# A change to a kernel

A Trainium2 kernel in raw Bass. Each change is traced through the code before it is run; then its result is given, and at the end why.

## The inputs

From the reference program:

~~~python
D_MODEL = 1024
BATCH = 1
SEQ = 256
DEPTH = 1
M_HEADS = 4
M_HEAD_DIM = 128
M_WIDTH = M_HEADS * M_HEAD_DIM
M_CONV = 4
M_CHUNK = 64
A_HEADS = 8
A_HEAD_DIM = 64
A_WIDTH = A_HEADS * A_HEAD_DIM
MOBA_BLOCK = 256
MOBA_TOPK = 3
Q_BLOCK = 64
ROPE_THETA = 10000.0
D_FF = ((8 * D_MODEL + 3 * 256 - 1) // (3 * 256)) * 256
N_MOD = 6
IN_SPLITS = (M_WIDTH, M_WIDTH, M_WIDTH, M_WIDTH, M_HEADS, M_HEADS, A_WIDTH, A_WIDTH, A_WIDTH, D_MODEL, D_MODEL)
D_IN = 4 * M_WIDTH + 2 * M_HEADS + 3 * A_WIDTH + 2 * D_MODEL
F_GATE_OFFSET = 4 * M_WIDTH + M_HEADS
RMS_EPS = 1e-6
POOL_WINDOWS = (2, 4, 8, 16)
N_POOL_GROUPS = len(POOL_WINDOWS)
POOL_GROUP_DIM = D_MODEL // 8
POOL_WIDTH = N_POOL_GROUPS * POOL_GROUP_DIM
SSD_WIDTH = D_MODEL
SSD_HEAD_DIM = 64
SSD_HEADS = SSD_WIDTH // SSD_HEAD_DIM
SSD_GROUPS = 2
HEADS_PER_GROUP = SSD_HEADS // SSD_GROUPS
SSD_STATE = 128
SSD_CONV = 4
SSD_CHUNK = 128
CONV_DIM = SSD_WIDTH + 2 * SSD_GROUPS * SSD_STATE
PEER_HEADS = 8
D_KEY = 256
def setup_inputs(seed=0):
    out = dict(first_inputs(seed))
    for name, value in second_inputs(seed + 1).items():
        if name != "x":
            out[name + "_2"] = value
    return out
def setup_inputs(seed=0):
    import zlib
    import numpy as np
    out = dict(_drawn_inputs(seed))
    spreads = {}
    factors = {'ada_b': 2.704,
     'norm1_g': 8.0,
     'norm2_g': 7.099,
     'conv_b': 64.0,
     'm_norm_g': 8.0,
     'norm_mix_2': 6.003,
     'norm_ffn_2': 22.064,
     'pool_b_2': 8.0,
     'pool_scale_2': 3.61,
     'conv_b_2': 21.836,
     'd_skip_2': 200.0,
     'ssd_norm_2': 36.118,
     'norm_final_2': 25.711}
    for name, (base, spread) in spreads.items():
        noise = np.random.default_rng([zlib.crc32(name.encode()), seed]).standard_normal(out[name].shape)
        drawn = base * np.exp(spread * noise) if base else spread * noise
        out[name] = jnp.asarray(drawn.astype(out[name].dtype))
    for name, factor in factors.items():
        out[name] = (out[name] * factor).astype(out[name].dtype)
    return out
~~~

## The kernel

This version passes the check below. Parts that the changes do not touch are left out, as marked.

~~~python
from contextlib import ExitStack, contextmanager
import concourse.bass as bass
from concourse import mybir
F32 = mybir.dt.float32
F32R = mybir.dt.float32r
F16 = mybir.dt.float16
I32 = mybir.dt.int32
U32 = mybir.dt.uint32
ALU = mybir.AluOpType
ACT = mybir.ActivationFunctionType
AX = mybir.AxisListType
P = 128
T = 256
NT = T // P
D = 1024
KC = D // P
MH, MD = 4, 128
# ... lines 18 to 21 left out
SH, SP = 16, 64
SG = 2
POOLS = (2, 4, 8, 16)
NPOOL = len(POOLS)
XBC = 12
# ... lines 27 to 51 left out
SLOTS = 4
HALF = 512
RING_A = (("tok_v", 4), ("gates", 1), ("mixers", 40), ("ssq2", 1), ("gate", 22),
          ("ssq_both", 1), ("win2_pool", 4), ("win2_z", 8), ("ssd_decay", 16), ("x_scale", 1), ("ssq_ssd", 1), ("ssq_ffn", 1), ("query", 16),
          ("experts", 128))
RING_D = (("ssq1", 1), ("tok_qk", 4), ("qk", 8), ("attn_scores", 8), ("m_decay", 4), ("gate_cols", 1), ("m_scores", 4),
          ("m_out", 4), ("ymT", 4), ("proj", 16), ("wout", 8), ("up", 22), ("down", 4), ("dt", 1), ("xbc", 12), ("dt_cols", 1),
          ("xs_tok", 4), ("pool", 4), ("cb", 2), ("ssd", 8), ("wout2", 4), ("scores", 16), ("picksT", 4))
BANKS = 4
# ... lines 61 to 75 left out
A_AT, D_AT = starts(RING_A), starts(RING_D)
# ... lines 77 to 84 left out
class Count:
# ... lines 86 to 88 left out
    def value(self, back=0):
        return self.n - back if self.loop is None else self.loop + (self.n - back)
@contextmanager
def repeat(eng, times, per):
    before = {c: c.n for c in per}
    with eng.Fori(0, times) as i:
        for c, k in per.items():
            c.loop = i * k
        yield i
    for c, k in per.items():
        assert c.n - before[c] == k, (c.n - before[c], k)
        c.loop, c.n = None, before[c] + k * times
class Own:
    def __init__(self, eng, sem):
        self.eng, self.sem, self.count = eng, sem, Count()
# ... lines 104 to 131 left out
def two_mixers_program(nc, x, c, c_2, pos, cols_in, bias_tok, pool_w, keys, ada, ada2, gates, tok, feat, proj,
                       wout, gateup, down, dt, win2, wout2, query, expert_down, expert_up, out):
    with ExitStack() as ctx:
        def sb(name, shape, dt=F32):
            return ctx.enter_context(nc.sbuf_tensor(name, shape, dt))
        sems = {}
        def sem(name):
            if name not in sems:
                sems[name] = ctx.enter_context(nc.semaphore(name))
            return sems[name]
        psA = ctx.enter_context(nc.psum_tensor("psA", [P, BANKS, 512], F32))
# ... lines 143 to 148 left out
        RAW, HI, LO, X_AT, M_AT, H_AT, ARENA = 0, 4096, 6144, 8192, 10240, 12288, 16384
        raw = at_place("raw", RAW, SLOTS * 1024)
        w_hi = at_place("w_hi", HI, SLOTS * HALF, F32R)
        w_lo = at_place("w_lo", LO, SLOTS * HALF, F32R)
        xT = at_place("xT", X_AT, KC * T)[:, :].rearrange("p (k t) -> p k t", t=T)
        mT = at_place("mT", M_AT, KC * T)[:, :].rearrange("p (k t) -> p k t", t=T)
# ... lines 155 to 158 left out
        ident = sb("ident", [P, P])
# ... lines 160 to 236 left out
        after = ADA_SLOTS * D + 2 * D
# ... lines 238 to 240 left out
        xbcT = part(arena, at, XBC, T)
# ... lines 242 to 255 left out
        PADDED = T + 16
        pool_a = part(arena, at, NPOOL, PADDED)
        at += NPOOL * PADDED
        pool_b = part(arena, at, NPOOL, PADDED)
        at += NPOOL * PADDED
        inv_t = part(arena, at, 2, T)
# ... lines 262 to 270 left out
        LOW_ROWS = 32
        u_hi, u_lo = [at_place(n, M_AT + k * 1024, 1024, F32R)[:, :].rearrange("p (k t) -> p k t", t=T)
                      for k, n in enumerate(("u_hi", "u_lo"))]
        U = arena[:, :].rearrange("p (e t) -> p e t", t=T)
# ... lines 275 to 280 stand in the diff
        nmx = part(small, 32, 16)
        sums = part(small, 48, 16)
        rsums = part(small, 64, 16)
        m_stat = part(small, 80, 5, NT * MH)
        s_cols = part(small, 128, 2, NT, SH)
        a_col = part(small, 192, 2)
        both_w = part(small, 208, KC, 2)
        roots = part(small, 224, 2, NT)
        inverses = part(small, 228, 2, NT)
# ... lines 290 to 292 left out
        rinv = sb("rinv", [P, T])
# ... lines 294 to 323 left out
        def col(name, j=0, n=1, parts=P):
            a, w = COLS[name]
            assert j + n <= w
            return cols[0:parts, a + j:a + j + n]
        def sel(h, heads):
            return ident[0:heads, h:h + 1].broadcast_to([heads, P])
        raw_full = [sem(f"raw_full{s}") for s in range(SLOTS)]
        ada_full = [sem(f"ada_full{s}") for s in range(2 * KC)]
        raw_first_full = [sem(f"raw_first_full{s}") for s in range(SLOTS)]
        hi_ready, lo_ready, half_used, ada_used = sem("hi_ready"), sem("lo_ready"), sem("half_used"), sem("ada_used")
# ... lines 334 to 337 left out
        def _(sp):
            sp.dma_start(c_one, c[:, :]).then_inc(sem("c_in"), 16)
# ... lines 340 to 384 left out
            for u in range(Z_N):
# ... lines 386 to 388 left out
                if u == 12:
                    sp.dma_start(c_row[:, 1, :], c_2.broadcast_to([P, D])).then_inc(sem("c_in"), 16)
# ... lines 391 to 417 left out
            sp.wait_ge(d_drained, D_AT["down"] + 4)
            sp.dma_start(pool_wt, pool_w[:, :, :]).then_inc(sem("pool_w_in"), 16)
            sp.dma_start(keysT, keys[:, :, :]).then_inc(sem("keys_in"), 16)
# ... lines 421 to 425 left out
                    load_ada(ada2[u // 2 + 40])
            stream(lambda u: expert_down[u], 128)
            stream(lambda u: expert_up[:, u, :], 128 - LAST_EXPERTS)
# ... lines 429 to 436 stand in the diff
        def _(pool):
            own = Own(pool, sem("pool_own"))
            own(nc.gpsimd.memset(ident[:, :], 0.0))
            own(nc.gpsimd.affine_select(out=ident[:, :], in_=ident[:, :], compare_op=ALU.not_equal, fill=1.0,
# ... lines 441 to 448 left out
            halves = Count()
            def lower_weights(n_units):
                for _ in range(2 * n_units):
                    n = halves.n
                    halves.n += 1
                    pool.wait_ge(hi_ready, halves.value())
                    s = n % SLOTS
                    nc.gpsimd.tensor_tensor(w_lo[:, s * HALF:(s + 1) * HALF], raw_half(n),
                                            w_hi[:, s * HALF:(s + 1) * HALF].bitcast(F32),
                                            ALU.subtract).then_inc(lo_ready, 1)
# ... lines 459 to 463 left out
            for first, n in ((0, DVE_FIRST), (DVE_LAST, MIX_FIRST + 2 - DVE_LAST),
                             (MIX_FIRST + 2, UNITS - DVE_LOWERS - MIX_FIRST - 2)):
                halves.n = 2 * first
                if first == MIX_FIRST + 2:
                    sum_heads()
                elif first:
                    pool.wait_ge(lo_ready, halves.n)
                peeled = n % 4 if first else n % 4 + 2 * SLOTS
                lower_weights(peeled)
                with repeat(pool, (n - peeled) // 4, {halves: 8}):
                    lower_weights(4)
# ... lines 475 to 480 stand in the diff
            own = Own(act, sem("act_own"))
            def silu_c(k):
                act.wait_ge(sem("c_in"), 16 * (k + 1))
# ... lines 484 to 487 left out
            rows = slice(0, TOK_BLOCKS)
            nc.scalar.copy(bias_hi[rows, :], bias_rows[rows, 0:512]).then_inc(sem("bias_hi"), 1)
            halves = Count()
# ... lines 491 to 493 left out
            def split_half():
                n = halves.n
                halves.n += 1
                if n >= SLOTS:
                    act.wait_ge(half_used, halves.value(SLOTS) + next_stage.n)
                if 8 <= n < 16 and n % 2 == 0:
                    act.wait_ge(raw_first_full[n // 2 % SLOTS], 16)
                elif n % 2 == 0:
                    at = 16 * (n // 8 + (1 if n < 8 else 0))
                    act.wait_ge(raw_full[n // 2 % SLOTS], at if halves.loop is None else halves.loop * 2 + at)
                nc.scalar.copy(w_hi[:, n % SLOTS * HALF:(n % SLOTS + 1) * HALF], raw_half(n)).then_inc(hi_ready, 1)
            def split(n_units=1):
                for _ in range(2 * n_units):
                    split_half()
            def table_of_roots():
                nc.scalar.activation(one_root, eps[:, 0:1], ACT.Sqrt)
            def square(src, sq, j, n, ready, signal):
                act.wait_ge(*ready)
                nc.scalar.activation(sq[:, j:j + n, :], src[:, j:j + n, :], ACT.Square,
                                     scale=D ** -0.5).then_inc(sem(signal), 1)
# ... lines 514 to 516 left out
            def roots_of(name):
                if name == "ssq_both":
                    A.count.n += 1
                    act.wait_ge(a_ready, A_AT[name] + 1)
                    b = psA[:, A_AT[name] % BANKS, :]
                    sums = b[:, 0:2 * NT].rearrange("p (t c) -> p c t", c=2)
                    nc.scalar.activation(roots[:, 0, :], sums[:, 0, :], ACT.Sqrt,
                                         bias=eps[:, 0:1]).then_inc(sem("x_roots"), 1)
                    nc.scalar.activation(roots[:, 1, :], sums[:, 1, :], ACT.Sqrt,
                                         bias=eps_both).then_inc(sem("roots"), 1)
                else:
                    A.free(nc.scalar.activation(rms[:, :], A.bank()[:, 0:T], ACT.Sqrt, bias=eps[:, 0:1]))
            def norm_modulated(name, sq, shifts, ready=None, split_behind=None):
# ... lines 530 to 532 left out
                for j in range(KC):
                    norm_modulated.n += 1
                    act.wait_ge(sem("xn_ready"), norm_modulated.n)
                    nc.scalar.activation(h_hi[:, j, :], sq[:, j, :], ACT.Identity, bias=shifts[:, j:j + 1],
                                         scale=1.0).then_inc(sem("h_hi"), 1)
# ... lines 538 to 541 left out
            for k in range(KC // 2):
                act.wait_ge(sem(f"x_in{k // 2}"), 16)
                nc.scalar.activation(xn[:, 2 * k:2 * k + 2, :], xT[:, 2 * k:2 * k + 2, :], ACT.Square,
                                     scale=D ** -0.5).then_inc(sem("x_squares"), 1)
# ... lines 546 to 551 left out
            nc.scalar.activation(rms[:, :], psD[:, D_AT["ssq1"] % BANKS, 0:T], ACT.Sqrt,
                                 bias=eps[:, 0:1]).then_inc(d_drained, 1)
            def first_h(j):
                act.wait_ge(ada_used, 2 * j + 2)
                nc.scalar.activation(scale_cols[:, 0, j:j + 1], mods[:, 0, KC + j:KC + j + 1], ACT.Identity,
                                     bias=scale_b[:, j:j + 1], scale=col("norm1", j))
                own(nc.scalar.activation(mods[:, 0, j:j + 1], mods[:, 0, j:j + 1], ACT.Identity,
                                         bias=col("ada_b", j), scale=1.0))
                act.wait_ge(sem("x_inverted"), j + 1)
                own(nc.scalar.activation(xn[:, j, :], xn[:, j, :], ACT.Identity, bias=mods[:, 0, j:j + 1],
                                         scale=scale_cols[:, 0, j:j + 1]))
                nc.scalar.copy(h_hi[:, j, :], xn[:, j, :]).then_inc(sem("h_hi"), 1)
            act.wait_ge(sem("scale_b"), 1)
            for j in range(0, KC, 2):
                split(1)
                first_h(j)
                split(1)
                first_h(j + 1)
                split(1)
# ... lines 571 to 573 left out
            act.wait_ge(ada_used, 2 * KC)
            for k in range(2):
                own(nc.scalar.copy(c_row[:, 0, k * 512:(k + 1) * 512], c_banks[:, k * 512:(k + 1) * 512]))
            act.sem_inc(sem("c_kept"), 1)
# ... lines 578 to 584 stand in the diff
                nc.scalar.activation(r_l[0:n, :], r_u[0:n, :], ACT.Ln).then_inc(sem("row_ln"), 1)
            split(1)
            for t in range(NT):
                A.free(nc.scalar.copy(v_tok[:, t, :], A.bank()))
            split(5)
            for t in range(NT):
                A.free(nc.scalar.copy(v_ext[:, t, :, 0:MD], A.bank().rearrange("p (h d) -> p h d", h=MH)))
            A.count.n += 1
            def qk_bias(j):
                split(1)
# ... lines 595 to 597 left out
                nc.scalar.activation(b[:, T:2 * T], b[:, 0:T], ACT.Identity,
                                     bias=col("b_feat", j)).then_inc(sem("qk_biased"), 1)
# ... lines 600 to 604 left out
            def m_silu(first):
                for j in range(first, first + 4):
                    act.wait_ge(d_drained, D_AT["qk"] + j + 1)
                    nc.scalar.activation(convT[:, j, :], convT[:, j, :], ACT.Silu,
                                         bias=col("conv_b", j)).then_inc(sem("m_qk"), 1)
            def softmax_exp(first):
                if first == 0:
                    act.wait_ge(sem("m_rows"), 1)
                    nc.scalar.activation(r_e[0:MH, :], r_t[0:MH, :], ACT.Exp, scale=-1.0).then_inc(sem("exp_m"), 1)
# ... lines 614 to 620 left out
            def m_decay_exp(first):
                act.wait_ge(sem("m_cols"), 1)
                for h in range(first, first + 2):
                    act.wait_ge(sem("m_args"), h + 1)
                    for t in range(NT):
                        a = mw[:, h, 0:T] if t == 0 else mw[:, h, T:3 * P]
                        nc.scalar.activation(a, a, ACT.Exp, bias=m_cols[:, 0, h, t:t + 1]).then_inc(sem("m_w"), 1)
# ... lines 628 to 630 left out
            def m_root():
                act.wait_ge(sem("m_ms"), 1)
                nc.scalar.activation(m_stat[:, 3, :], m_stat[:, 2, :], ACT.Sqrt,
                                     scale=1.0 / MD).then_inc(sem("m_rms"), 1)
            def upper_ym():
                for j in range(MH):
                    act.wait_ge(d_drained, D_AT["ymT"] + j + 1)
                    nc.scalar.copy(y_hi[:, j, :], ymT[:, j, :]).then_inc(sem("y_hi"), 1)
# ... lines 639 to 645 left out
            for u in range(8, Z_N):
                split_half()
                A.free(nc.scalar.activation(zT[:, u, :], A.bank()[:, 0:T], ACT.Identity,
                                            bias=col("b_feat", u)))
# ... lines 650 to 716 left out
            def xbc_silu(j):
                act.wait_ge(d_drained, D_AT["xbc"] + j + 1)
                nc.scalar.activation(xbcT[:, j, :], xbcT[:, j, :], ACT.Silu,
                                     bias=col("conv_b2", j)).then_inc(sem("xbc"), 1)
# ... lines 721 to 724 left out
            act.wait_ge(sem("dt_rows"), 1)
            for at, n in ((0, 0), (T, P)):
                nc.scalar.copy(u_rows[0:SH, at:at + T - n], r_u[0:SH, n:T]).then_inc(sem("u_upper"), 1)
# ... lines 728 to 745 left out
            for h in range(SH):
# ... lines 747 to 750 left out
                A.free(nc.scalar.activation(ssd_w[:, h % 4, T:3 * P], b[:, T:3 * P], ACT.Exp,
                                            bias=s_cols[:, 0, 1, h:h + 1]))
# ... lines 753 to 791 left out
            nc.scalar.activation(late[:, 0:T], picked[:, 2, :], ACT.Exp, scale=-1.0).then_inc(sem("gate_exp"), 1)
            act.wait_ge(sem("gate_exp"), 1)
            nc.scalar.activation(picked[:, 2, :], picked[:, 2, :], ACT.Exp).then_inc(sem("gate_exp"), 1)
            hots = Count()
            def lower_hots(t):
                n = hots.n
                hots.n += 1
                for j in range(GROUP):
                    at = (GROUP + 1) * n + j + 2
                    act.wait_ge(sem("one_hots"), at if hots.loop is None else hots.loop * (GROUP + 1) + at)
                    nc.scalar.activation(hot_lo[:, n % GROUPS, j, :], hot[:, n % GROUPS, 1, j, :],
                                         ACT.Copy, scale=picksT[:, 3, bass.ds(t + j, 1)]).then_inc(sem("hot_lo"), 1)
            ones_n = Count()
            for j in range(EARLY + 8, P - LATE):
# ... lines 806 to 808 left out
                if P - LATE - 6 <= j < P - LATE - 2:
                    if j == P - LATE - 6:
                        act.wait_ge(sem("picked"), 1)
                    for _ in range(2):
                        e = P - LATE + EARLY + 2 * ones_n.n
                        ones_n.n += 1
                        nc.scalar.copy(arena[:, e * T:(e + 2) * T],
                                       ones[:, :].unsqueeze(1).broadcast_to([P, 4, P])).then_inc(sem("last_ones"), 1)
# ... lines 817 to 825 left out
            def u_upper(j, slot):
                nc.scalar.copy(u_hi[:, slot, :], U[:, j, :]).then_inc(sem("u_hi"), 1)
            def next_expert(j, slot):
                split(1)
                u_upper(j, slot)
# ... lines 831 to 834 left out
            act.wait_ge(sem("gated"), T // GROUP)
            u_upper(0, 0)
            u_upper(1, 1)
# ... lines 838 to 848 stand in the diff
                act.wait_ge(sem("x_final"), j + n)
                nc.scalar.activation(U[:, j:j + n, :], xT[:, j:j + n, :], ACT.Square,
                                     scale=D ** -0.5).then_inc(sem("final_squares"), 1)
# ... lines 852 to 865 stand in the diff
            own = Own(dve, sem("dve_own"))
            V = nc.vector
            own(V.memset(eps_both, EPS * EPS))
# ... lines 869 to 873 left out
            def ada_block(which, j, c=None):
# ... lines 875 to 878 left out
                dve.wait_ge(ada_full[s], at)
                block = ada_place(n)
                V.scalar_tensor_tensor(out=block, in0=block, scalar=1.0,
# ... lines 882 to 895 stand in the diff
                                    col(bias, lo * KC, (hi - lo) * KC), ALU.add))
            def gains(which, k, vec, name):
                own(V.scalar_tensor_tensor(out=scale_cols[:, k, :], in0=mods[:, which, vec * KC:(vec + 1) * KC],
                                           scalar=1.0, in1=col(name, 0, KC), op0=ALU.add, op1=ALU.mult))
            def diagonal(dst, root_cols, inverse_cols, signal):
                own(V.reciprocal(inverse_cols, root_cols))
                for t in range(NT):
                    V.tensor_scalar(dst[:, t, :], ident[:, :], inverse_cols[:, t:t + 1], None,
                                    ALU.mult).then_inc(sem(signal), 1)
            def inverse_root(name):
                if name != "ssq_both":
                    inverse = rinv[:, :] if name != "ssq_ssd" else psA[:, A_AT[name] % BANKS, T:2 * T]
                    dve.wait_ge(*((sem("y_roots"), 1) if name == "ssq_ssd" else (a_drained, A_AT[name] + 1)))
# ... lines 909 to 914 left out
            def scaled(dst, src, gain, inverse, signal):
                for j in range(KC):
                    V.scalar_tensor_tensor(out=dst[:, j, :], in0=src[:, j, :], scalar=gain[:, j:j + 1],
                                           in1=inverse, op0=ALU.mult, op1=ALU.mult).then_inc(sem(signal), 1)
            def norm_modulated(name, xn_, gain, shift):
                inverse = inverse_root(name)
                for j in range(KC + 1):
# ... lines 922 to 925 left out
                    if j >= 1:
                        norm_modulated.n += 1
                        dve.wait_ge(sem("h_hi"), norm_modulated.n)
                        V.scalar_tensor_tensor(out=h_lo[:, j - 1, :], in0=xn_[:, j - 1, :],
                                               scalar=shift[:, j - 1:j], in1=h_hi[:, j - 1, :].bitcast(F32),
                                               op0=ALU.add, op1=ALU.subtract).then_inc(sem("h_lo"), 1)
# ... lines 932 to 934 left out
            def lower(dst, src, upper, signal):
                V.tensor_tensor(dst, src, upper.bitcast(F32), ALU.subtract).then_inc(sem(signal), 1)
# ... lines 937 to 957 left out
            V.tensor_copy(block_r[rows, :], ident[rows, 0:TOK_BLOCKS]).then_inc(sem("bias_lo"), 1)
            dve.wait_ge(sem("bias_hi"), 1)
            V.tensor_tensor(bias_lo[rows, :], bias_rows[rows, 0:512], bias_hi[rows, :].bitcast(F32),
                            ALU.subtract).then_inc(sem("bias_lo"), 1)
# ... lines 962 to 967 left out
            def inverted(j):
                V.tensor_tensor(xn[:, j, :], xT[:, j, :], rinv[:, :], ALU.mult).then_inc(sem("x_inverted"), 1)
# ... lines 970 to 988 left out
            for b in range(2):
                for t in range(NT):
# ... lines 991 to 997 left out
                    own(V.tensor_tensor(d[:, 0, :, :], d[:, 0, :, :], s[:, 1, :, :], ALU.subtract))
                    Dr.free(V.tensor_tensor(d[:, 1, :, :], d[:, 1, :, :], s[:, 0, :, :], ALU.add), settle=True)
            own(V.memset(r_s[0:SH, :], 0.0))
            dve.wait_ge(sem("c_kept"), 1)
            for j in range(3):
                ada_block(0, 2 * KC + j)
            dve.wait_ge(a_ready, A_AT["gates"] + 1)
            b = psA[:, A_AT["gates"] % BANKS, :]
# ... lines 1006 to 1027 stand in the diff
                for k in range(2):
                    b = Dr.bank()
                    if biased is not None:
                        dve.wait_ge(biased, j + k + 1)
                    banks.append(b[:, at:at + T])
                for back in range(CONV):
                    for k in range(2):
                        tap = cols[:, w + (j + k) * CONV + CONV - 1 - back:w + (j + k) * CONV + CONV - back]
                        if back == 0:
                            ins = V.tensor_scalar(dst[:, j + k, :], banks[k], tap, None, ALU.mult)
                        else:
                            dve.wait_ge(own.sem, own.count.value(1 if back < CONV - 1 else 1 - k))
                            ins = V.scalar_tensor_tensor(out=dst[:, j + k, back:T], in0=banks[k][:, 0:T - back],
                                                         scalar=tap, in1=dst[:, j + k, back:T],
                                                         op0=ALU.mult, op1=ALU.add)
                        if back < CONV - 1:
                            ins.then_inc(own.sem, 1)
                            own.count.n += 1
                        else:
                            Dr.free(ins)
            def conv_qk(j):
                conv_pair(j, convT, "conv_w", T, sem("qk_biased"))
# ... lines 1050 to 1057 left out
            V.tensor_tensor(r_t[R, :], r_abs[R, :], r_u[R, :], ALU.add).then_inc(sem("m_rows"), 1)
            V.tensor_scalar(r_f[R, :], r_u[R, :], -1.0, None, ALU.mult).then_inc(sem("neg_m"), 1)
# ... lines 1060 to 1165 left out
            for j in range(KC):
# ... lines 1167 to 1174 left out
                if j == KC - 2:
                    lows.n = 2 * DVE_FIRST
                    dve.wait_ge(lo_ready, lows.n)
# ... lines 1178 to 1187 left out
            def up_chunk(j, behind=True):
                b = Dr.bank()
                dve.wait_ge(a_drained, j + (A_AT["gate"] + 1))
# ... lines 1191 to 1212 left out
            own(V.tensor_tensor(scale_cols[:, 0, :], scale_cols[:, 0, :], col("normf", 0, KC), ALU.mult))
            gains(1, 1, 4, "norm_ffn")
            residual_all(mods[:, 0, 5 * KC:6 * KC])
            norm_modulated("ssq_both", xn2, scale_cols[:, 0, :], mods[:, 1, 0:KC])
            dve.wait_ge(sem("x_roots"), 1)
            diagonal(x_diag, roots[:, 0, :], inverses[:, 0, :], "x_diag")
            S = slice(0, SH)
# ... lines 1220 to 1238 stand in the diff
            for at, n in ((0, 0), (T, P)):
                V.tensor_tensor(u_rows[low, at:at + T - n], r_u[S, n:T],
                                u_rows[S, at:at + T - n].bitcast(F32), ALU.subtract).then_inc(sem("u_lower"), 1)
            for j in range(8, XBC, 2):
                conv_pair(j, xbcT, "conv_w2", 0)
# ... lines 1244 to 1254 left out
            def pool_sums(g):
                if g == 0:
                    dve.wait_ge(a_drained, A_AT["win2_pool"] + NPOOL)
# ... lines 1258 to 1262 left out
            def pool_means():
                wins = [bufs[(g + 1) % 2][:, g, 16:PADDED] for g in range(NPOOL)]
                for g, win in enumerate(wins):
                    own(V.scalar_tensor_tensor(out=win, in0=inv_t[:, 0, :], scalar=1.0 / POOLS[g], in1=win,
                                               op0=ALU.max, op1=ALU.mult))
                    V.tensor_tensor(win, win, z2T[:, Z2_POOL + g, :], ALU.subtract).then_inc(sem("pooled"), 1)
# ... lines 1269 to 1275 left out
                Dr.free(V.tensor_scalar(mixT[:, g, :], Dr.bank()[:, 0:T], col("pool_b", g), col("pool_scale", g),
                                        ALU.add, ALU.mult))
# ... lines 1278 to 1281 left out
            def ssd_weights(j):
                g = j // (KC // SG)
                dve.wait_ge(a_drained, A_AT["ssd_decay"] + 2 * j + 2)
# ... lines 1285 to 1378 left out
            def one_hots(t):
                n = hots.n
                hots.n += 1
                if n >= GROUPS:
                    dve.wait_ge(sem("gate_banks"), hots.value(GROUPS))
# ... lines 1384 to 1391 left out
            def gate_experts(t):
                n = gates_n.n
                gates_n.n += 1
                dve.wait_ge(sem("gate_banks"), gates_n.value())
# ... lines 1396 to 1399 left out
            def multiply_late(j):
                late_n.n += 1
                dve.wait_ge(sem("late_acts"), late_n.value())
                dve.wait_ge(sem("gated"), gates_n.value())
                b = psA[:, (A_AT["experts"] + P - LATE + late_n.n - 1) % BANKS, :]
                V.tensor_tensor(U[:, j, :], b[:, T:2 * T], U[:, j, :], ALU.mult).then_inc(a_drained, 1)
                dve.wait_ge(a_drained, late_n.value() + (A_AT["experts"] + P - LATE))
            one_hots(0)
            one_hots(GROUP)
            dve.wait_ge(a_drained, A_AT["experts"] + P - LATE)
# ... lines 1410 to 1424 left out
            lows.n = 2 * (UNITS - DVE_LOWERS)
            dve.wait_ge(lo_ready, lows.n)
            def u_lower(j, slot, n):
                dve.wait_ge(sem("u_hi"), n)
                lower(u_lo[:, slot, :], U[:, j, :], u_hi[:, slot, :], "u_lo")
            multiply_late(P - 2)
            lower_weights()
            u_lower(0, 0, 1)
# ... lines 1433 to 1444 stand in the diff
                V.tensor_copy(y_tok[:, 1, h * HALF:(h + 1) * HALF], psA[:, 2 * h + 1, :]).then_inc(sem("y_second"), 1)
                for k in range(2 * h, 2 * h + 2):
                    dve.wait_ge(sem("y_turned"), k + 1)
                    for z in range(2):
                        residual(2 * k + z, psD[:, k, z * T:(z + 1) * T],
                                 mods[:, 1, 5 * KC:6 * KC]).then_inc(sem("x_final"), 1)
            dve.wait_ge(sem("final_roots"), 1)
# ... lines 1452 to 1458 stand in the diff
            Dr = Fill(pe, psD, d_ready, d_drained)
            mm = nc.tensor.matmul
            halves = Count()
            norms = Count()
            def half():
                n = halves.n
                halves.n += 1
                pe.wait_ge(lo_ready, halves.value())
                s = slice(n % SLOTS * HALF, (n % SLOTS + 1) * HALF)
                return w_hi[:, s], w_lo[:, s]
# ... lines 1469 to 1492 left out
            def ssq_both(src, weights, between):
# ... lines 1494 to 1739 left out
            def dt_cols():
                pe.wait_ge(sem("dt_rows"), 1)
# ... lines 1742 to 1756 left out
            def cb(g):
                pe.wait_ge(sem("xbc"), XBC)
                bs_, cs_ = xbcT[:, KC + g, :], xbcT[:, KC + SG + g, :]
                b = Dr.bank()
                mm(b[:, 0:T], bs_[:, 0:P], cs_, start=True, stop=True)
                Dr.full(mm(b[:, T:3 * P], bs_[:, P:T], cs_[:, P:T], start=True, stop=True))
            def pooled(g):
                pe.wait_ge(sem("pool_w_in"), 16)
                pe.wait_ge(sem("pooled"), g + 1)
                b = Dr.bank()
                Dr.full(mm(b[:, 0:T], pool_wt[:, g, :], (pool_b, pool_a)[g % 2][:, g, 16:PADDED],
# ... lines 1768 to 1773 stand in the diff
                    step, *which = behind[j]
                    step(*which)
            stage_ends()
            def ssd_decay(h):
                b = A.bank()
                rows = slice(0, LOW_ROWS + SH)
                mm(b[:, 0:3 * P], picks_r[rows, h:h + 1].broadcast_to([LOW_ROWS + SH, P]), u_rows[rows, :],
                   start=True, stop=False, skip_group_check=True)
                A.full(mm(b[:, 0:3 * P], ident_r, mask_r, start=False, stop=True, skip_group_check=True))
# ... lines 1783 to 1795 left out
            pe.wait_ge(sem("u_lower"), 2)
# ... lines 1797 to 1814 left out
            def key_scores(j):
                pe.wait_ge(a_drained, A_AT["query"] + j + 1)
# ... lines 1817 to 1842 left out
            def spread(_):
# ... lines 1844 to 1847 left out
                if n >= GATE_BANKS:
                    pe.wait_ge(sem("gated"), groups.value(GATE_BANKS))
# ... lines 1850 to 1867 left out
            def expert(j, n, first=False):
                pe.wait_ge(sem("u_lo"), n)
                u = (u_hi[:, j % 4, :], u_lo[:, j % 4, :])
                for h in range(2):
                    w = half()
                    for t in range(NT):
                        if first:
                            late_unit = P - BANKS + (2 * h + t - A_AT["experts"] - P) % BANKS
                            pe.wait_ge(a_drained, A_AT["experts"] + late_unit + 1)
# ... lines 1877 to 1891 left out
            for h in range(2):
                for j in range(LAST_EXPERTS):
# ... lines 1894 to 1896 left out
                    for t in range(NT):
                        u = [part_[:, j, t * P:(t + 1) * P] for part_ in (u_hi, u_lo)]
                        done = product(psA[:, 2 * h + t, :], u, w, start=False, stop=j == LAST_EXPERTS - 1,
# ... lines 1900 to 1906 stand in the diff
            turned(3)
            def squares_in_columns(j, first=False, last=False):
                for t in range(NT):
                    done = mm(psA[:, 0, 2 * t:2 * t + 2], U[:, j, t * P:(t + 1) * P], ones[:, 0:2],
                              start=first and t == 0, stop=last, skip_group_check=True)
                return done
# ... lines 1913 to 1919 stand in the diff
            for t in range(NT):
                last = mm(psA[:, 1, t * P:(t + 1) * P], inverses[:, 0, t:t + 1].broadcast_to([P, P]), ident[:, :],
                          start=True, stop=True)
            last.then_inc(sem("final_rows"), 1)
def kernel(**inputs):
    import numpy as np
    import concourse.bacc as bacc
    from concourse.bass_utils import run_bass_kernel_spmd
    a = {k: np.asarray(v) for k, v in inputs.items()}
    f32 = np.float32
# ... lines 1930 to 2000 left out
~~~

## The check

Each version is built for the chip and then run in the instruction-level simulator with its race detector on. The run must end, and the outputs must be finite and agree with the reference within bounds. A version can fail by a data race, a semaphore race, a deadlock, NaN or inf, wrong values, a read of memory that it has not written, or a refusal by the build. The simulator fills memory that was never written with NaN and refuses most reads of bytes that still belong to an earlier tile.

## Change 1, to the kernel above

~~~diff
--- before.py
+++ after.py
@@ -275,6 +275,9 @@
         def row(i):
             return late[:, i * T:(i + 1) * T]
         r_i, r_f, r_abs, r_e, r_u, r_t, r_l, r_s = [row(i) for i in range(8)]
+        rows_1 = psA[:, (A_AT["ssq_both"] + 1) % BANKS, :]
+        rows_2 = psA[:, (A_AT["ssq_both"] + 2) % BANKS, :]
+        l_row, inv_row, e_row = rows_1[:, 0:T], rows_1[:, T:2 * T], rows_2[:, 0:T]
         small = part(late, 2048, 256)
         m_cols = part(small, 0, 2, MH, NT)
         mx = part(small, 16, 16)
@@ -429,8 +432,8 @@
             for h in range(2):
                 for u in range(128 - LAST_EXPERTS, 128, 2):
                     load(expert_up[:, u:u + 2, h * HALF:(h + 1) * HALF], HALF)
-            for k in range(KC // 2):
-                sp.wait_ge(sem("y_ready"), 2 * k + 2)
+            for k in (1, 2, 0, 3):
+                sp.wait_ge(*((sem("y_ready"), 2 * k) if k else (sem("y_first_pair"), 2)))
                 sp.dma_start(out[:, 2 * k:2 * k + 2, :], mT[:, 2 * k:2 * k + 2, :]).then_inc(sem("out_stored"), 16)
             sp.wait_ge(sem("out_stored"), 16 * (KC // 2))
         @block.gpsimd
@@ -475,6 +478,10 @@
             pool.wait_ge(sem("final_squares"), 2)
             own(nc.gpsimd.tensor_tensor(U[:, 0:2, :], U[:, 0:2, :], U[:, 2:4, :], ALU.add))
             nc.gpsimd.tensor_tensor(U[:, 0, :], U[:, 0, :], U[:, 1, :], ALU.add).then_inc(sem("first_squares"), 1)
+            pool.wait_ge(sem("x_gained"), 2)
+            pool.wait_ge(sem("final_copied"), 1)
+            for j in range(2):
+                nc.gpsimd.tensor_tensor(mT[:, j, :], U[:, KC + j, :], rinv[:, :], ALU.mult).then_inc(sem("y_first_pair"), 1)
         @block.scalar
         def _(act):
             A = Empty(act, psA, a_ready, a_drained)
@@ -578,7 +585,8 @@
             def log1p_exp(k, between=None):
                 n = MH if k == 0 else SH
                 act.wait_ge(sem("row_abs"), k + 1)
-                nc.scalar.activation(r_e[0:n, :], r_abs[0:n, :], ACT.Exp, scale=-1.0).then_inc(sem("row_exp"), 1)
+                e = r_e if k == 0 else e_row
+                nc.scalar.activation(e[0:n, :], r_abs[0:n, :], ACT.Exp, scale=-1.0).then_inc(sem("row_exp"), 1)
                 if between:
                     between()
                 act.wait_ge(sem("row_u"), k + 1)
@@ -838,11 +846,17 @@
             activate_late(last=True)
             split(1)
             next_stage()
-            with repeat(act, (P - 4) // 4, {halves: 8}) as i:
+            with repeat(act, (P - 8) // 4, {halves: 8}) as i:
                 for j in range(4):
                     next_expert(i * 4 + (2 + j), (2 + j) % 4)
-            for j in range(P - 2, P):
-                u_upper(j, j % 4)
+            for j in range(P - 6, P - 4):
+                next_expert(j, j % 4)
+            split(1)
+            u_upper(P - 4, 0)
+            u_upper(P - 3, 1)
+            for j in (2, 3):
+                split_half()
+                u_upper(P - 4 + j, j)
             split(2)
             table_of_roots()
             def final_square(j, n):
@@ -852,14 +866,18 @@
             for h in range(2):
                 act.wait_ge(sem("y_banks"), 2 * h + 1)
                 nc.scalar.copy(y_tok[:, 0, h * HALF:(h + 1) * HALF], psA[:, 2 * h, :]).then_inc(sem("y_first"), 1)
-                final_square(4 * h, 2)
                 if h == 0:
-                    final_square(2, 2)
-            final_square(6, 1)
-            final_square(7, 1)
+                    for j in range(2):
+                        final_square(2 * j, 2)
+                        nc.scalar.activation(U[:, KC + j, :], xT[:, j, :], ACT.Identity, bias=0.0,
+                                             scale=col("norm_final", j)).then_inc(sem("x_gained"), 1)
+            for j in range(4, KC):
+                final_square(j, 1)
             act.wait_ge(sem("final_sums"), 1)
             nc.scalar.activation(roots[:, 0, :], psA[:, 0, 0:2 * NT].rearrange("p (t c) -> p c t", c=2)[:, 0, :],
                                  ACT.Sqrt, bias=eps[:, 0:1]).then_inc(sem("final_roots"), 1)
+            act.wait_ge(sem("final_rows"), 1)
+            nc.scalar.copy(rinv[:, :], psA[:, 1, 0:T]).then_inc(sem("final_copied"), 1)
         @block.vector
         def _(dve):
             Dr = Empty(dve, psD, d_ready, d_drained)
@@ -882,14 +900,16 @@
                                        in1=c_row[:, which, :] if c is None else c, op0=ALU.mult, op1=ALU.mult,
                                        accum_out=mods[:, which, bass.ds(j, 1)]).then_inc(ada_used, 1)
             lows = Count()
+            def lower_half():
+                n = lows.n
+                lows.n += 1
+                dve.wait_ge(hi_ready, lows.value())
+                w = slice(n % SLOTS * HALF, (n % SLOTS + 1) * HALF)
+                V.tensor_tensor(w_lo[:, w], raw[:, n % 8 * HALF:(n % 8 + 1) * HALF], w_hi[:, w].bitcast(F32),
+                                ALU.subtract).then_inc(lo_ready, 1)
             def lower_weights(n_units=1):
                 for _ in range(2 * n_units):
-                    n = lows.n
-                    lows.n += 1
-                    dve.wait_ge(hi_ready, lows.value())
-                    w = slice(n % SLOTS * HALF, (n % SLOTS + 1) * HALF)
-                    V.tensor_tensor(w_lo[:, w], raw[:, n % 8 * HALF:(n % 8 + 1) * HALF], w_hi[:, w].bitcast(F32),
-                                    ALU.subtract).then_inc(lo_ready, 1)
+                    lower_half()
             def ada_bias(which, lo, hi, bias, blocks):
                 dve.wait_ge(ada_used, blocks)
                 own(V.tensor_tensor(mods[:, which, lo * KC:hi * KC], mods[:, which, lo * KC:hi * KC],
@@ -1006,22 +1026,25 @@
             own(V.tensor_scalar(r_i[0:MH, :], b[0:MH, 0:T], col("b_i", parts=MH), None, ALU.add))
             own(V.tensor_scalar(r_f[0:MH, :], b[32:32 + MH, 0:T], col("b_f", parts=MH), None, ALU.add))
             dve.sem_inc(a_drained, 1)
-            def log1p_exp(k, n, behind_sum, behind_error, behind_inverse=None):
+            def log1p_exp(k, n, behind_sum, behind_error, behind_inverse=None, before_exp=None):
+                e, inv, ln = (r_e, r_abs, r_l) if k == 0 else (e_row, inv_row, l_row)
                 V.scalar_tensor_tensor(out=r_abs[0:n, :], in0=r_f[0:n, :], scalar=-1.0, in1=r_f[0:n, :],
                                        op0=ALU.mult, op1=ALU.max).then_inc(sem("row_abs"), 1)
+                if before_exp:
+                    before_exp()
                 dve.wait_ge(sem("row_exp"), k + 1)
-                V.tensor_scalar(r_u[0:n, :], r_e[0:n, :], 1.0, None, ALU.add).then_inc(sem("row_u"), 1)
+                V.tensor_scalar(r_u[0:n, :], e[0:n, :], 1.0, None, ALU.add).then_inc(sem("row_u"), 1)
                 behind_sum()
                 dve.wait_ge(sem("row_u"), k + 1)
-                own(V.scalar_tensor_tensor(out=r_t[0:n, :], in0=r_u[0:n, :], scalar=-1.0, in1=r_e[0:n, :],
+                own(V.scalar_tensor_tensor(out=r_t[0:n, :], in0=r_u[0:n, :], scalar=-1.0, in1=e[0:n, :],
                                            op0=ALU.add, op1=ALU.subtract))
                 behind_error()
-                own(V.reciprocal(r_abs[0:n, :], r_u[0:n, :]))
+                own(V.reciprocal(inv[0:n, :], r_u[0:n, :]))
                 if behind_inverse:
                     behind_inverse()
-                own(V.tensor_tensor(r_t[0:n, :], r_t[0:n, :], r_abs[0:n, :], ALU.mult))
+                own(V.tensor_tensor(inv[0:n, :], r_t[0:n, :], inv[0:n, :], ALU.mult))
                 dve.wait_ge(sem("row_ln"), k + 1)
-                own(V.tensor_tensor(r_l[0:n, :], r_l[0:n, :], r_t[0:n, :], ALU.subtract))
+                own(V.tensor_tensor(ln[0:n, :], r_l[0:n, :], inv[0:n, :], ALU.subtract))
             def conv_pair(j, dst, weights, at, biased=None):
                 w = COLS[weights][0]
                 banks = []
@@ -1220,19 +1243,21 @@
             own(V.memset(r_s[S, :], 0.0))
             Dr.free(V.tensor_scalar(r_f[S, :], Dr.bank()[S, 0:T], col("dt_bias", parts=SH), None, ALU.add),
                     settle=True)
+            def pool_consts():
+                own(V.memset(inv_t[:, 0, :], 1.0))
+                own(V.tensor_tensor_scan(inv_t[:, 1, :], inv_t[:, 0, :], inv_t[:, 0, :], 0.0, ALU.add, ALU.max))
+                own(V.memset(pool_a[:, :, 0:16], 0.0))
+                own(V.memset(pool_b[:, :, 0:16], 0.0))
+                own(V.reciprocal(inv_t[:, 0, :], inv_t[:, 1, :]))
             log1p_exp(1, SH, lambda: conv_pair(0, xbcT, "conv_w2", 0), lambda: None,
-                      lambda: conv_pair(2, xbcT, "conv_w2", 0))
-            own(V.scalar_tensor_tensor(out=r_i[S, :], in0=r_f[S, :], scalar=0.0, in1=r_l[S, :],
+                      lambda: conv_pair(2, xbcT, "conv_w2", 0), pool_consts)
+            own(V.scalar_tensor_tensor(out=r_i[S, :], in0=r_f[S, :], scalar=0.0, in1=l_row[S, :],
                                        op0=ALU.max, op1=ALU.add))
             dve.wait_ge(sem("a_exp"), 1)
-            own(V.tensor_scalar(r_t[S, :], r_i[S, :], a_col[S, 0:1], -1.0, ALU.mult, ALU.mult))
-            V.tensor_tensor_scan(r_u[S, :], r_t[S, :], r_s[S, :], 0.0, ALU.add, ALU.add).then_inc(sem("dt_rows"), 1)
+            own(V.tensor_scalar(inv_row[S, :], r_i[S, :], a_col[S, 0:1], -1.0, ALU.mult, ALU.mult))
+            V.tensor_tensor_scan(r_u[S, :], inv_row[S, :], r_s[S, :], 0.0, ALU.add,
+                                 ALU.add).then_inc(sem("dt_rows"), 1)
             conv_pair(4, xbcT, "conv_w2", 0)
-            own(V.memset(inv_t[:, 0, :], 1.0))
-            own(V.tensor_tensor_scan(inv_t[:, 1, :], inv_t[:, 0, :], inv_t[:, 0, :], 0.0, ALU.add, ALU.max))
-            own(V.memset(pool_a[:, :, 0:16], 0.0))
-            own(V.memset(pool_b[:, :, 0:16], 0.0))
-            own(V.reciprocal(inv_t[:, 0, :], inv_t[:, 1, :]))
             conv_pair(6, xbcT, "conv_w2", 0)
             dve.wait_ge(sem("u_upper"), 2)
             low = slice(LOW_ROWS, LOW_ROWS + SH)
@@ -1433,12 +1458,19 @@
             multiply_late(P - 1)
             lower_weights()
             u_lower(1, 1, 2)
-            with repeat(dve, (P - 4) // 4, {lows: 8}) as i:
+            with repeat(dve, (P - 8) // 4, {lows: 8}) as i:
                 for j in range(4):
                     lower_weights()
                     u_lower(i * 4 + (j + 2), (j + 2) % 4, i * 4 + (j + 3))
-            for j in range(P - 2, P):
+            for j in range(P - 6, P - 4):
+                lower_weights()
                 u_lower(j, j % 4, j + 1)
+            lower_weights()
+            u_lower(P - 4, 0, P - 3)
+            u_lower(P - 3, 1, P - 2)
+            for j in (2, 3):
+                lower_half()
+                u_lower(P - 4 + j, j, P - 3 + j)
             lower_weights(2)
             for h in range(2):
                 dve.wait_ge(sem("y_banks"), 2 * h + 2)
@@ -1452,7 +1484,9 @@
             V.reciprocal(inverses[:, 0, :], roots[:, 0, :]).then_inc(sem("final_inverse"), 1)
             dve.wait_ge(sem("final_rows"), 1)
             dve.wait_ge(sem("x_final"), KC)
-            scaled(mT, xT, col("norm_final", 0, KC), psA[:, 1, 0:T], "y_ready")
+            for j in range(2, KC):
+                V.scalar_tensor_tensor(out=mT[:, j, :], in0=xT[:, j, :], scalar=col("norm_final", j),
+                                       in1=psA[:, 1, 0:T], op0=ALU.mult, op1=ALU.mult).then_inc(sem("y_ready"), 1)
         @block.tensor
         def _(pe):
             A = Fill(pe, psA, a_ready, a_drained)
@@ -1768,6 +1802,7 @@
                            start=True, stop=True))
             behind = {0: (dt_cols,), 1: (turn_xs, 0), 2: (turn_xs, 1), 3: (turn_xs, 2), 4: (turn_xs, 3),
                       8: (pooled, 0), 9: (pooled, 1), 10: (pooled, 2), 11: (pooled, 3)}
+            pe.wait_ge(sem("dt_rows"), 1)
             for j in range(NPOOL + KC):
                 unit(A, h_parts)
                 if j in behind:
@@ -1900,7 +1935,7 @@
                                        opens=t == 0)
                         if j == LAST_EXPERTS - 1:
                             done.then_inc(sem("y_banks"), 1)
-                    if h == 1 and j == 0:
+                    if h == 1 and j == 1:
                         turned(0)
                         turned(1)
             turned(2)
@@ -1913,7 +1948,7 @@
             pe.wait_ge(sem("first_squares"), 1)
             squares_in_columns(0, first=True)
             for j in range(4, KC):
-                pe.wait_ge(sem("final_squares"), (3, 3, 4, 5)[j - 4])
+                pe.wait_ge(sem("final_squares"), j - 1)
                 done = squares_in_columns(j, last=j == KC - 1)
             done.then_inc(sem("final_sums"), 1)
             pe.wait_ge(sem("final_inverse"), 1)
~~~

### Trace

**1. The hunks, in order.**
- Rows: `rows_1`, `rows_2` are psA banks (`A_AT["ssq_both"]`+1, +2) % 4; `l_row`, `inv_row` share one bank and `e_row` has the other.
- SP: output pairs stored in order 1, 2, 0, 3; pair 0 waits `y_first_pair`.
- GpSimd: new products into `mT[:, 0:2]` from `U[:, 8:10]` and `rinv`.
- ACT `log1p_exp`: for k = 1, exp goes to `e_row`.
- ACT tail: the expert loop is shortened and the last four are unrolled with `split_half`.
- ACT finish: squares regrouped, `x_gained` writes, and a copy of psA bank 1 to `rinv`.
- DVE: `lower_half` factored out; `log1p_exp` renamed buffers; `pool_consts` moved earlier; tail loop; final products for j = 2..7.
- PE: wait on `dt_rows` before the win2 loop; `turned` moved to j == 1; thresholds `j - 1`.

**2. Which banks are the rows?** RING_A sums: tok_v 0, gates 4, mixers 5, ssq2 45, gate 46, ssq_both 68, win2_pool 69. 68 % 4 = 0, so `rows_1` is bank 1 and `rows_2` bank 2. Their earlier contents are gate units 65 and 66. `up_chunk` has DVE wait `a_drained` through the gates, and the dt rows come after that norm. ACT writes `e_row` only after `row_abs` 2, which DVE signals after that work. The next PE writer of bank 1 is unit 69, in the win2 loop, which now begins with `pe.wait_ge(sem("dt_rows"), 1)`. The scan that increments `dt_rows` is the last reader of `inv_row`; the reads of `e_row` and `l_row` are earlier and passed through `own`. The new rows are protected from PE.

**3. Are the operands legal?** `r_t` takes `r_u` from SBUF and `e` from PSUM. The inverse product takes `r_t` and `inv`; the subtraction takes `r_l` and `inv`; `r_i` takes `r_f` and `l_row`; the scan takes `inv_row` and `r_s`. Each has one PSUM tensor input, the limit in the Trainium skill's PSUM page, and all are F32. Initial writes: ACT writes `e_row` before `row_exp`, the reciprocal writes `inv_row`, and the subtraction writes `l_row`. For k = 0 only the product's destination moves from `r_t` to `r_abs`; later `r_abs` uses lie partly in unshown lines.

**4. Can the `dt_rows` wait deadlock?** Before `dt_rows`, DVE needs the dt bank, xbc 0 to 3, `row_exp`, `row_ln` and `a_exp`. RING_D places xbc before dt_cols, and dt_cols is `behind[0]` of the win2 loop, so xbc fills precede the new wait. Moreover, conv_pair(4) follows `dt_rows`, so with four psD banks PE could not fill all xbc units before that point anyway. The new wait adds no cycle.

**5. `pool_consts` earlier.** It writes `inv_t` and the pads of `pool_a` and `pool_b`, after the dt matmul result was drained, hence after the down phase. Its `own` calls chain the memset, scan and reciprocal. Arena lines before it are partly left out, and no printed reader overlaps.

**6. Tail counts on ACT.** Earlier splits give units 0 and 1. The loop has (128 - 8)//4 = 30 trips: first j = 2..5, a middle trip i = 15 gives 62..65, last 118..121. Then 122 and 123, `split(1)` is unit 124, two half splits are unit 125, and `split(2)` is 126 and 127. The total is 128 units, as before.

Slot reuse: halves 248 and 249 wait `half_used` of 245 and 246 (relative), so unit 122 is consumed. `u_upper(124, 0)` and `u_upper(125, 1)` overwrite experts 120 and 121. Half 250 waits 247, then slot 2 (expert 122) is overwritten. Half 251 waits 248, so both halves of unit 123 are used before slot 3 is overwritten. Those close.

**7. Tail counts on DVE.** `u_lower(124, 0, 125)`, `(125, 1, 126)`, `(126, 2, 127)`, `(127, 3, 128)` match ACT's `u_hi` increments. `lower_half` 250 waits `hi_ready` 251, which carries ACT's free-slot wait along. Total `lows` is again 30*8 plus the peeled halves, closing at 256 relative.

**8. `turned` later.** PE reaches h = 1, j = 1 after halves 252 and 253; ACT's `split(2)` needs at most half 251 consumed. So the y copies are reachable and `turned(0)` can be satisfied.

**9. Final squares.** Two pair squares give `final_squares` 1 and 2, which GpSimd awaits; singles j = 4..7 give 3..6. PE's `j - 1` is 3, 4, 5, 6: exact. `U[:, 8]` and `U[:, 9]` are written after `x_final` 2, so `xT` 0 and 1 are final. Whether `y_tok` shares those arena columns stands in omitted lines.

**10. Stores.** DVE increments `y_ready` for j = 2..7. k = 1 waits 2, k = 2 waits 4, k = 3 waits 6; pair 0 waits `y_first_pair` 2 from GpSimd. Each threshold covers its pair. GpSimd reads only SBUF: `U` and `rinv`, after `x_gained` 2 and `final_copied` 1.

**11. Who reads psA bank 1 at the end?** PE writes `psA[:, 1, t * P:(t + 1) * P]` and increments `final_rows`. ACT has `act.wait_ge(sem("final_rows"), 1)` followed by `nc.scalar.copy(rinv[:, :], psA[:, 1, 0:T])`. DVE has `dve.wait_ge(sem("final_rows"), 1)`, then `x_final` KC, which is already satisfied because the squares consumed all of x, then six products with `in1=psA[:, 1, 0:T]`. Both engines are released by one increment.

Is there an order between them? `final_copied` is awaited by GpSimd alone; DVE never waits for it. ACT does not wait `y_ready`. So the ACT read of 256 columns on all 128 partitions and DVE's first reads run together, in the same bank and the same quadrants. The PSUM page says any two different engines on one bank × quadrant collide, ScalarE read with VectorE read included, with wrong data for the readers. The old version had DVE alone reading this bank. The pattern elsewhere, ACT on banks 0 and 2 and DVE on 1 and 3 for `y_tok`, keeps the engines apart; here nothing does.

**12. Weighing.** The ring rows, unrolled tail, store order and semaphore thresholds all close on printed lines. The simultaneous reads of psA bank 1 by ACT and DVE do not close, and they are started by the same semaphore on every schedule. Since both are reads of the same values, only a check of bank conflicts would report it; an ordinary data-race test on bytes would not, which leaves considerable room for a pass. The forecast is a PSUM bank conflict at the final copy to `rinv`.

Verdict before the run: it fails with a data race (chance of passing: 46 in 100).

### Result

The version failed with a data race.

~~~text
PsumBankConflict: PSUM bank conflict (core 0): DVE READ(psA) and the earlier Activation READ(psA) both use PSUM bank 1, partitions 0-31, and nothing orders them: the earlier instruction is Activation instruction #1800 and engine DVE is only synchronized with Activation instructions through #1799.
Prior Instruction I-3339 : ACT TensorCopy wait:S[final_rows]>=1 out=[dt.float32@rinv_set:[[256, 128], [1, 256]]] in=[dt.float32@psA_set+512:[[2048, 128], [1, 256]]]  update:S[final_copied]++1
Current Instruction I-6422 : DVE TensorScalarPtr wait:S[x_final]>=8 out=[dt.float32@mT_53_set+512:[[2048, 128], [1, 256]]] in=[dt.float32@xT_52_set+512:[[2048, 128], [1, 256]], dt.float32@cols_set+210:[[336, 128], [1, 1]], dt.float32@psA_set+512:[[2048, 128], [1, 256]]] op0=AluOpType.mult reverse0=False op1=AluOpType.mult reverse1=False apply_transpose=False is_tensor_scalar_addr=False is_scalar_tensor_tensor=True is_tensor_tensor_scan=False negate_second_output=False  update:S[y_ready]++1
~~~

## Trying a fix

Step 11 found this fault: Activation instruction #1800 is the added copy from `psA[:, 1, 0:T]` to `rinv`, and DVE, synchronized only through #1799, reads bank 1 in its first final product. DVE needs to wait for `final_copied`; the GpSimd products already do.

~~~diff
--- before.py
+++ after.py
@@ -1484,4 +1484,5 @@
             V.reciprocal(inverses[:, 0, :], roots[:, 0, :]).then_inc(sem("final_inverse"), 1)
             dve.wait_ge(sem("final_rows"), 1)
+            dve.wait_ge(sem("final_copied"), 1)
             dve.wait_ge(sem("x_final"), KC)
             for j in range(2, KC):
~~~

The copy increments `final_copied` on completion, so all six DVE reads of bank 1 now follow the ACT read. The copy needs only `final_rows` and earlier ACT work, none of which waits for these products, so no cycle appears. The count is one and nothing resets it. The remaining risk is a later fault hidden so far, in the GpSimd products on `mT` or in the reordered stores; the printed waits cover both. Chance of passing: 91 in 100.

The patched version passed the check.

The pass confirms that DVE's wait for `final_copied` removes the reported conflict and that the added wait does not deadlock; the patched version was not run on a chip. The patch cures the fault. It gives up only the overlap of ACT's copy with DVE's final products. Every hunk of the change stays, though no run tested one alone. The printed lines show no second place to mend.

## Why change 1 failed

The rule is in the Trainium skill's PSUM page: the hardware does not arbitrate, and a ScalarE read at the same time as a VectorE read on one bank and quadrant raises `PSUM_COLLISION`. Before the change DVE alone read the row of inverses, so its wait on PE was enough. On a chip colliding readers mostly get wrong data, so harm follows whenever the reads overlap, which the shared release makes likely (not run).

The trace in hindsight. The forecast was right. Step 11 decided it and holds. Step 2 is wrong in one detail: not every read of `e_row` passes through `own`. The first, which makes `r_u`, increments `row_u`, and DVE waits for that count before the scan, so the order it concludes stands. The result settles step 12's doubt: the race detector does report two reads of one bank. Recounted: 68 % 4 = 0 puts the rows in banks 1 and 2; 30 trips cover experts 2 to 121; the singles' thresholds are 3 to 6. Step 3 (later `r_abs` uses), step 5 (arena lines) and step 9 (`y_tok` columns) rested partly on left-out lines. The patched version leaves the ring rows, tail loops and store order unchanged and passed, which settles those for the check only.

To carry over. When a change adds a second reader of a PSUM result on another engine, check that the two engines' reads of that bank and quadrant are ordered; a shared wait on the producer does not order them, and reads against reads count.
